# A change to a kernel

A Trainium2 kernel in raw Bass. Each change is traced through the code before it is run; then its result is given, and at the end why.

## The inputs

From the reference program:

~~~python
D_MODEL = 2048
BATCH = 1
SEQ = 256
DEPTH = 1
DEC_BATCH = 8
DEC_SEQ = 1
PAST_LEN = 2048
PAGE_SIZE = 128
A_HEADS = 4
A_DK = 128
A_DV = 128
A_WIDTH = A_HEADS * A_DV
B_HEADS = 8
B_DK = 128
B_DV = 128
B_WIDTH = B_HEADS * B_DV
C_BLOCKS = 8
C_WIDTH = 512
C_BLOCK = C_WIDTH // C_BLOCKS
RG_C = 8.0
CONV_W = 4
MIX_WIDTH = A_WIDTH + B_WIDTH + C_WIDTH
D_FF = -(-8 * D_MODEL // (3 * 256)) * 256
CHUNK = 64
NORM_EPS = 1e-6
L2_EPS = 1e-6
IN_SIZES = (A_HEADS * A_DK, A_HEADS * A_DK, A_WIDTH, A_WIDTH,
            B_HEADS * B_DK, B_HEADS * B_DK, B_WIDTH, B_WIDTH,
            B_HEADS, B_HEADS,
            C_WIDTH, C_WIDTH)
IN_TOTAL = sum(IN_SIZES)
kernel_name = "hybrid_hgrn2_gdn_rglru_decode_step"
~~~

The reference program's inputs, by name, type and shape:

~~~text
x_prompt: float32 [1, 256, 2048]
x_sample: float32 [8, 1, 2048]
state_hgrn: float32 [1, 8, 4, 128, 128]
state_gdn: float32 [1, 8, 8, 128, 128]
state_gdn_conv: float32 [1, 8, 3, 3072]
state_rglru_h: float32 [1, 8, 512]
state_rglru_conv: float32 [1, 8, 3, 512]
ln_mix_pre: float32 [1, 2048]
ln_mix_post: float32 [1, 2048]
ln_ffn_pre: float32 [1, 2048]
ln_ffn_post: float32 [1, 2048]
w_in: float32 [1, 2048, 7184]
w_out: float32 [1, 2048, 2048]
a_lb_logits: float32 [1, 512]
a_norm: float32 [1, 128]
b_conv_w: float32 [1, 4, 3072]
b_A_log: float32 [1, 8]
b_dt_bias: float32 [1, 8]
b_norm: float32 [1, 128]
c_conv_w: float32 [1, 4, 512]
c_conv_b: float32 [1, 512]
c_wa: float32 [1, 8, 64, 64]
c_ba: float32 [1, 512]
c_wx: float32 [1, 8, 64, 64]
c_bx: float32 [1, 512]
c_lam: float32 [1, 512]
w_gate: float32 [1, 2048, 5632]
w_up: float32 [1, 2048, 5632]
w_down: float32 [1, 5632, 2048]
~~~

## The kernel

This version passes the check below. Parts that the changes do not touch are left out, as marked.

~~~python
from contextlib import ExitStack
from math import log
import concourse.bass as bass
from concourse import mybir
F32 = mybir.dt.float32
F32R = mybir.dt.float32r
ALU = mybir.AluOpType
ACT = mybir.ActivationFunctionType
AX = mybir.AxisListType
ds = bass.ds
P = 128
L = 256
NB = 8
T = L + NB
# ... lines 15 to 26 left out
LEVELS = 7
CONVW = 4
XW = 3 + L + NB * CONVW
# ... lines 30 to 48 left out
def hybrid_layer(nc, x_prompt, x_sample, state_hgrn, state_gdn, state_gdn_conv, state_rglru_h, state_rglru_conv,
# ... lines 50 to 54 left out
    with ExitStack() as ctx:
        at = [16640]
        place = {}
        def put(name, shape, dt=F32, offset=None):
            size = 4
            for s in shape[1:]:
                size *= s
            if offset is None:
                offset = at[0]
                at[0] += -(-size // 32) * 32
            assert offset + size <= 229368, (name, offset + size)
            place[name] = offset
            return nc.alloc_sbuf_tensor_at(name, [*shape], dt, offset=offset)
# ... lines 68 to 75 left out
        masks = put("masks", [P, 1 + LEVELS, P])
# ... lines 77 to 81 left out
        ident = masks[:, 0, :]
        eps = consts[:, 0:1]
        overlay = at[0]
# ... lines 85 to 92 left out
        hist_b = put("hist_b", [P, NB, 3, 24])
        gates = put("gates", [P, 6, 4, 4])
        sgates = put("sgates", [P, 2, 4, 16])
        lamc = put("lamc", [P, 2, 4])
# ... lines 97 to 102 stand in the diff
        nrm = put("nrm", [P, 2, 2, T])
        oT = put("oT", [P, 2, T])
        nwT = put("nwT", [P, 2, P])
        decay = put("decay", [P, 4, P])
        eb = put("eb", [P, 4, P])
        kb = put("kb", [P, 4, P])
# ... lines 109 to 112 left out
        QK = put("QK", [P, 4, P])
        TT = put("TT", [P, 4, P])
        u = put("u", [P, 4, P])
        Ss = put("Ss", [P, 16, P])
# ... lines 117 to 120 left out
        TM = rsv[:, 512:1024].rearrange("p (x t) -> p x t", x=4)
        lev = put("lev", [P, LEVELS, 512], offset=place["decay"])
        prod = sqv[:, 0:1024].rearrange("p (l t) -> p l t", l=8)
        attT = TT
        qA = u[:, :, :].rearrange("p (j c) t -> p j (c t)", j=2)
        q_s = small[:, 2, :]
        v_s = small[:, 4, :]
        bA = sqv[:, 0:512].rearrange("p (x t) -> p x t", x=4)
# ... lines 129 to 134 stand in the diff
        wbd = put("wbd", [P, 2, 4, P])
        xtok = [put("xtok0", [P, D], offset=place["kb"]), put("xtok1", [P, D], offset=place["sq"]),
                put("xtok2", [P, D], offset=place["AT"])]
        xn = put("xn", [P, 3, D], offset=place["cat_hi"])
        hF = put("hF", [P, KT, T], offset=place["cat_hi"])
        stage = put("stage", [P, 8, P], offset=place["nrm"])
        bab = put("bab", [16, T], offset=place["decay"])
        gw = put("gw", [P, KT, 16], offset=place["cat_hi"] + 12 * D)
        gw_hi = put("gw_hi", [P, KT, 16], F32R, offset=place["cat_hi"] + 12 * D + 1024)
        gw_lo = put("gw_lo", [P, KT, 16], F32R, offset=place["cat_hi"] + 12 * D + 2048)
        xss = put("xss", [P, 2, 3], offset=place["decay"] + 3840)
        gt = put("gt", [P, 3, 16], offset=place["decay"] + 2048)
        zz = put("zz", [P, 6, 28], offset=place["decay"] + 2304)
        sel = put("sel", [8, 2, 8, 8], offset=place["decay"] + 3072)
        bcA = put("bcA", [P, 8], offset=place["decay"] + 3648)
        bcD = put("bcD", [P, 8], offset=place["decay"] + 3680)
        gb = put("gb", [P, 2, 16], offset=place["decay"] + 3712)
        mixg = put("mixg", [P, KT, T], offset=place["decay"])
        rows = put("rows", [P, 4, P], offset=place["sq"])
        hid_hi = put("hid_hi", [P, FT, T], F32R, offset=overlay)
        hid_lo = put("hid_lo", [P, FT, T], F32R, offset=overlay + FT * T * 4)
        after = overlay + 2 * FT * T * 4
        sqo = put("sqo", [P, 2, 2, T], offset=after)
        sacc = put("sacc", [P, 2, T], offset=after + 32 * T)
        sgate = put("sgate", [P, 2, T], offset=after + 16 * T)
        hidF = put("hidF", [P, 2, T], offset=after + 24 * T)
        ffg = put("ffg", [P, KT, T], offset=place["act_lo"])
        ytok = put("ytok", [P, 3, D], offset=overlay)
        ps = ctx.enter_context(nc.psum_tensor("ps", [P, 8, 512], F32))
        def acc(par):
            return ps[:, 2 * par:2 * par + 2, 0:T]
        def quad(bank):
            return ps[:, bank, :].rearrange("p (x t) -> p x t", x=4)
# ... lines 168 to 192 left out
        mx = {n: sem("mx_" + n) for n in (
# ... lines 194 to 202 left out
            "kb",
# ... lines 204 to 209 left out
            "at",
# ... lines 211 to 224 left out
            "oc",
            "ks",
            "qkp",
# ... lines 228 to 233 stand in the diff
            "osq",
            "oss",
            "oln",
# ... lines 237 to 243 left out
        a_ = {n: sem("ha_" + n) for n in (
# ... lines 245 to 257 left out
            "at",
# ... lines 259 to 282 left out
        def _(sp):
# ... lines 284 to 288 left out
            def load(c, slot, src, first=False):
                if not first:
                    sp.wait_ge(lo_done, c - RING + 1)
                sp.dma_start(raw[:, slot], src).then_inc(raw_in[slot], 16)
# ... lines 293 to 317 left out
            sp.dma_start(bcA[:, :], b_A_log.broadcast_to([P, 8])).then_inc(bc_in, 16)
            sp.dma_start(bcD[:, :], b_dt_bias.broadcast_to([P, 8])).then_inc(bc_in, 16)
# ... lines 320 to 347 left out
            for q in range(4):
                cols = slice(512 * q, 512 * q + 512)
                for t, n in enumerate((P, P, NB)):
                    dst = y_prompt[0, t * P:(t + 1) * P, cols] if t < 2 else y_sample[:, 0, cols]
# ... lines 352 to 355 left out
                    sp.dma_start(dst, ytok[0:n, t, cols]).then_inc(y_out, 16)
            sp.wait_ge(y_out, 16 * 12)
        @block.gpsimd
        def _(pool):
# ... lines 360 to 388 left out
            def history(n, slot, tile0, is_c=False):
                if not isinstance(n, int) or n > 0:
                    pool.wait_ge(conv_done, n)
                hv = params[:, C_HIST:C_HIST + 96].rearrange("p (b j k) -> p b j k", j=3, k=4) if is_c else hist_b
                wv = params[:, C_CONV:C_CONV + 16].rearrange("p (j k) -> p j k", k=4) if is_c else \
                    params[:, B_CONV:B_CONV + 96].rearrange("p (j k) -> p j k", k=24)
                for t in range(2):
                    dst = xraw[:, slot, t, 3 + L:XW].rearrange("p (b j) -> p b j", j=CONVW)
                    src = hv[:, :, :, ds(tile0 + t, 1)].rearrange("p b j o -> p b (j o)")
                    pool.tensor_copy(dst[:, :, 0:3], src).then_inc(hist_in, 1)
# ... lines 399 to 402 left out
            def states(n, k, src):
                if not isinstance(n, int) or n > 0:
                    pool.wait_ge(mx["st"], 64 * n)
                settled()
                for j in range(2):
# ... lines 408 to 414 stand in the diff
                    pool.dma_start(dst_s[0, :, ds(2 * k + j, 1)].rearrange("b o d e -> d (b o) e"),
                                   Ss[:, 8 * j:8 * j + 8, :]).then_inc(mx["st"], 16)
                    pool.dma_start(dst_p[0, 0, ds(2 * k + j, 1)].rearrange("o d e -> d (o e)"),
                                   S[:, j, 1, :]).then_inc(mx["st"], 16)
            def b_mixer(n, between=None):
                states(n, n, state_gdn)
                pool.wait_ge(mx["dec"], n + 1)
                pool.tensor_tensor(decay[:, :, :], decay[:, :, :],
                                   upper[:, :].unsqueeze(1).broadcast_to([P, 4, P]), ALU.mult).then_inc(mx["cau"], 1)
                pool.wait_ge(mx["at"], 2 * n + 2)
                for l in range(2, LEVELS + 1):
# ... lines 426 to 431 left out
                    pool.tensor_tensor(AL, AT[:, :, :], masks[:, l, :].unsqueeze(1).broadcast_to([P, 4, P]),
# ... lines 433 to 440 left out
            for w, src in enumerate((c_wa, c_wx)):
                for h in range(2):
                    pool.dma_start(wbd[64 * h:64 * h + 64, w, :, 64 * h:64 * h + 64],
                                   src[0, h:8:2].rearrange("n i j -> i n j")).then_inc(wbd_in, 16)
# ... lines 445 to 465 left out
            for b in range(NB):
                src = rows[24 * b:24 * b + 24, 1] if b < 5 else rows[24 * (b - 5):24 * (b - 5) + 24, 2]
                pool.dma_start(o_gconv_s[0, b, 2].rearrange("(k p) -> k p", p=P), src).then_inc(tl_out, 16)
# ... lines 469 to 478 left out
        def _(pe):
# ... lines 480 to 499 left out
            pe.transpose(ps[:, 6, 0:112], stage[0:112, 0], ident[0:112, 0:112]).then_inc(par0_pe, 1)
# ... lines 501 to 522 left out
            def turn_x(q):
# ... lines 524 to 527 left out
                for k in range(4):
                    last = pe.transpose(ps[:, TURN_BANKS[q % 3], k * P:k * P + n],
                                        xtok[t][0:n, (k0 + k) * P:(k0 + k) * P + P], ident[0:n, 0:n])
# ... lines 531 to 545 left out
            def turn_gates():
                pe.wait_ge(st_dve, 7)
                for t in range(3):
                    n = P if t < 2 else NB
                    last = pe.transpose(ps[0:n, 6, 16 * t:16 * t + 16], bab[0:16, t * P:t * P + n], ident[0:16, 0:16])
                last.then_inc(st_pe, 1)
            def gating():
                pe.wait_ge(st_dve, 31)
                g2 = gt[:, 0:2, 8:16]
# ... lines 555 to 560 stand in the diff
                    if not isinstance(n, int) or n > 0:
                        pe.wait_ge(mx["ors"], n)
                    for i in range(4):
                        last = pe.matmul(ps[:, 4 + i, 0:T], ones[:, :], sq[:, i], start=True, stop=True)
                    last.then_inc(mx["ss"], 1)
                if hp == 3:
                    pe.wait_ge(mx["ln"], n + 1)
                    pe.wait_ge(mx["pair"], 2 * n + 2)
                    for x in range(4):
                        pe.matmul(ps[:, 4, x * P:x * P + P], pair[:, F_G, x:x + 1].broadcast_to([P, P]), upper[:, :],
                                  start=True, stop=True)
                    for x in range(4):
                        pe.matmul(ps[:, 5, x * P:x * P + P], pair[:, F_BETA, x:x + 1].broadcast_to([P, P]), ident,
                                  start=True, stop=True)
                    for x in range(4):
                        last = pe.transpose(ps[:, 7, x * P:x * P + P],
                                            qkv[:, 2, x // 2, (x % 2) * P:(x % 2) * P + P], ident)
                    last.then_inc(mx["bc"], 1)
                if hp == 5:
                    pe.wait_ge(mx["nrm"], 2 * n + 2)
                    for x in range(4):
                        last = pe.transpose(ps[:, 6, x * P:x * P + P],
                                            nrm[:, 1, x // 2, (x % 2) * P:(x % 2) * P + P], ident)
                    last.then_inc(mx["tr"], 1)
                if 7 <= hp <= 10:
# ... lines 586 to 588 left out
                    for x in range(4 * hp - 28, 4 * hp - 24):
                        last = pe.matmul(ps[:, 7, 2 * x:2 * x + 2], Ss[:, x, :],
                                         nrm[:, :, x // 8, L + x % 8], start=True, stop=True)
                    if hp == 10:
                        last.then_inc(mx["ks"], 1)
                if hp == 6:
                    pe.wait_ge(mx["kb"], n + 1)
                    pe.wait_ge(mx["eb"], n + 1)
                    pe.wait_ge(mx["d"], 2 * n + 2)
                    for x in range(4):
                        kn = nrm[:, 1, x // 2, (x % 2) * P:(x % 2) * P + P]
                        pe.matmul(ps[:, 4, x * P:x * P + P], kn, kb[:, x, :], start=True, stop=True)
# ... lines 601 to 606 stand in the diff
                if 12 <= hp <= 23:
                    l = 2 + (hp - 12) // 2
                    if hp % 2 == 0:
                        pe.wait_ge(mx["al"], 6 * n + l - 1)
                        pe.wait_ge(mx["t"], 12 * n + 2 * l - 3)
                        for x in range(4):
                            last = pe.matmul(ps[:, 4, x * P:x * P + P], AL[:, x, :], TM[:, x, :], start=True, stop=True)
                        last.then_inc(mx["x"], 1)
                    else:
                        pe.wait_ge(mx["xc"], 6 * n + l - 1)
                        for x in range(4):
                            last = pe.matmul(ps[:, 5, x * P:x * P + P], XM[:, x, :], TT[:, x, :], start=True, stop=True)
                        if l == LEVELS - 1:
                            for x in range(4):
# ... lines 621 to 636 stand in the diff
                        pe.matmul(ps[:, 4, j * P:j * P + P], TT[:, 2 * j, :], vb[:, 2 * j, :], start=True, stop=True)
                    for j in range(2):
                        last = pe.matmul(ps[:, 5, j * P:j * P + P], kbe[:, 2 * j + 1, :], TT[:, 2 * j + 1, :],
# ... lines 640 to 647 left out
                if hp == 26:
                    pe.wait_ge(mx["s1c"], n + 1)
                    for j in range(2):
                        o = ps[:, 4, 256 + j * P:256 + j * P + P]
                        pe.matmul(o, TT[:, 2 * j + 1, :], vb[:, 2 * j + 1, :], start=True, stop=False)
                        last = pe.matmul(o, nwT[:, j, :], S[:, j, 0, :], start=False, stop=True)
                    last.then_inc(mx["u1"], 1)
                if hp == 27:
# ... lines 656 to 659 left out
                    for x in range(4):
                        o = ps[:, 6, x * P:x * P + P]
                        last = pe.matmul(o, u[:, x, :], QK[:, x, :], start=True, stop=(x % 2 == 0))
# ... lines 663 to 673 left out
            def a_step(hp, n, k):
                if hp == 8:
                    pe.wait_ge(a_["wp"], 2 * k + 1)
                    pe.wait_ge(mx["ors"], n)
                    for x in range(4):
                        pe.transpose(ps[:, 6, x * P:x * P + P], kend_f[:, x, :], ident)
                    for x in range(4):
# ... lines 681 to 705 stand in the diff
                    pe.matmul(ps[:, b0, 0:P], nrm[:, 0, x // 2, t], qA[:, x // 2, t], start=True, stop=True)
                    for l in range(1, LEVELS + 1):
                        w = lev[:, l - 1, x * P:x * P + P]
                        last = pe.matmul(ps[:, b0 + l // 4, (l % 4) * P:(l % 4) * P + P], w, w, start=True, stop=True)
                    last.then_inc(a_["at"], 1)
                if 24 <= hp <= 26:
                    if hp == 24:
                        pe.wait_ge(a_["pr"], 8 * k + 8)
                    for x in range((0, 6, 11)[hp - 24], (6, 11, 16)[hp - 24]):
                        last = pe.matmul(ps[:, 7, x:x + 1], Ss[:, x, :], q_s[:, x:x + 1], start=True, stop=True)
# ... lines 716 to 803 left out
            pe.transpose(ps[0:80, 6, 3 * P:4 * P], tc[:, 0:80], ident).then_inc(tl_pe, 1)
# ... lines 805 to 870 left out
        def _(act):
            def A(out, in_, f=ACT.Copy, **kw):
                return act.activation(out, in_, f, **kw)
# ... lines 874 to 931 left out
            def evac_conv(g, par, n, slot, tail, tile0):
                acc_ready(g)
                act.wait_ge(hist_in, 4 * n + 4)
                A(xraw[:, slot, :, 3:3 + L], acc(par)[:, :, 0:L]).then_inc(raw_q, 1)
                new = xraw[:, slot, :, 3 + L:XW].rearrange("p t (b j) -> p t b j", j=CONVW)[:, :, :, 3]
                A(new, acc(par)[:, :, L:T]).then_inc(raw_q, 1)
                A(tail[:, 0:11, ds(tile0, 2)], acc(par)[:, :, L - 3:T].rearrange("p t k -> p k t"))\
                    .then_inc(drained[par], 1)
            def silu_conv(n, which, f=ACT.Silu):
                act.wait_ge(conv_done, n + 1)
                A(qkv[:, which, :, 0:L], conv[:, :, 0:L], f).then_inc(silu_done, 1)
                A(qkv[:, which, :, L:T], conv[:, :, L + 3:CW:CONVW], f).then_inc(silu_done, 1)
# ... lines 944 to 949 stand in the diff
                last.then_inc(mx["sdec"], 1)
            def b_step(pos, n):
                first = isinstance(n, int) and n == 0
# ... lines 953 to 965 left out
                if pos == 2:
                    act.wait_ge(mx["d"], 2 * n + 1)
                    A(eb[:, :, :], quad(4), ACT.Exp).then_inc(mx["eb"], 1)
                if pos == 3:
                    act.wait_ge(mx["d"], 2 * n + 2)
                    A(decay[:, :, :], decay[:, :, :], ACT.Exp).then_inc(mx["dec"], 1)
                if 6 <= pos <= 11:
# ... lines 973 to 978 stand in the diff
                        act.wait_ge(mx["pair"], 2 * n + 2)
                    decay_states(n, pos - 6, spair[:, 0, :])
                if pos == 12:
                    act.wait_ge(mx["u0"], n + 1)
                    A(u[:, 0:4:2, :], quad(4)[:, 0:2]).then_inc(mx["u0c"], 1)
                    A(nwT[:, :, :], quad(5)[:, 0:2], scale=-1.0).then_inc(mx["u0c"], 1)
                    act.wait_ge(mx["s1"], n + 1)
                    A(S[:, :, 0, :], quad(6)[:, 0:2]).then_inc(mx["s1c"], 1)
                if pos == 13:
                    act.wait_ge(mx["u1"], n + 1)
                    A(u[:, 1:4:2, :], quad(4)[:, 2:4]).then_inc(mx["u1c"], 1)
                finish(pos, n)
            def finish(pos, n):
                if pos == 13:
                    act.wait_ge(mx["so"], n + 1)
                    A(oT[:, :, 0:L], ps[:, 6, :].rearrange("p (j t) -> p j t", j=2)).then_inc(mx["oc"], 1)
# ... lines 995 to 1004 left out
            def a_step(pos, n, k):
                if pos == 0:
# ... lines 1007 to 1009 left out
                    A(nrm[:, 1], qkv[:, 1], ACT.Abs).then_inc(a_["ln"], 1)
                    act.wait_ge(a_["ln"], 3 * k + 1)
                    A(nrm[:, 1], nrm[:, 1], ACT.Exp, scale=-1.0).then_inc(a_["ln"], 1)
                    act.wait_ge(a_["ln"], 3 * k + 2)
                    A(nrm[:, 1], nrm[:, 1], ACT.Ln, bias=1.0).then_inc(a_["ln"], 1)
                if pos == 1:
                    act.wait_ge(a_["lf"], 2 * k + 1)
                    A(small[:, 0, :].rearrange("p (j b) -> p j b", j=2), nrm[:, 1, :, L:T], ACT.Exp).then_inc(a_["fs"], 1)
                    act.wait_ge(a_["lf"], 2 * k + 2)
                    A(nrm[:, 0], nrm[:, 0], ACT.Exp).then_inc(a_["k"], 1)
                if pos in (3, 5):
                    h = slice(0, 4) if pos == 3 else slice(4, 7)
                    act.wait_ge(a_["d"], 14 * k + (8 if pos == 3 else 14))
                    A(lev[:, h], lev[:, h], ACT.Exp).then_inc(a_["e"], 1)
                if pos == 2:
                    act.wait_ge(a_["b"], 4 * k + 4)
                    for x in range(4):
                        A(kend_f[:, x, :], bA[:, x, :], ACT.Exp, scale=-1.0, bias=bA[:, x, P - 1:P]).then_inc(a_["ex"], 1)
                    A(nwT[:, :, :], bA[:, 1:4:2, :], ACT.Exp).then_inc(a_["ex"], 1)
                    A(small[:, 1, 0:4], bA[:, :, P - 1], ACT.Exp).then_inc(a_["ex"], 1)
                if pos == 4:
# ... lines 1031 to 1036 stand in the diff
                        act.wait_ge(a_["fs"], k + 1)
                    decay_states(n, pos - 4, small[:, 0, :])
                if pos == 12:
                    act.wait_ge(mx["s1"], n + 1)
                    A(S[:, :, 0, :], quad(4)[:, 0:2]).then_inc(mx["s1c"], 1)
                finish(pos, n)
            def round_(r, kind, prev, mixer):
                for pos in range(SLOTS):
# ... lines 1045 to 1059 left out
                    if kind == "b" and pos in (6, 10, 14):
                        if not isinstance(r, int) or r > 0:
                            act.wait_ge(mx["nrm"], 2 * r)
                            if pos == 14:
                                act.wait_ge(mx["us"], 6 * r)
# ... lines 1065 to 1080 left out
            def free_qkv(r, q):
                n = r - 1
                if n < B_ROUNDS:
                    act.wait_ge(mx["nrm"], 2 * n + 2)
                    if q == 2:
                        act.wait_ge(mx["us"], 6 * n + 6)
# ... lines 1087 to 1121 left out
            def rg_step(pos):
# ... lines 1123 to 1125 left out
                if pos == 1:
# ... lines 1127 to 1132 left out
                    for t in range(4):
                        A(ca[:, t], nrm[:, t // 2, t % 2], ACT.Exp, scale=lamc[:, 0, t:t + 1]).then_inc(c_["a"], 1)
                    for t in range(4):
                        A(cth[:, t], nrm[:, t // 2, t % 2], ACT.Tanh, scale=lamc[:, 1, t:t + 1]).then_inc(c_["a"], 1)
# ... lines 1137 to 1156 left out
            def out_norm(n, bank):
                act.wait_ge(o_pe, n + 1)
                A(rbc[:, :], ps[:, bank, 0:T], ACT.Ln, scale=1.0 / D, bias=eps).then_inc(o_r, 1)
# ... lines 1160 to 1220 left out
        def _(dve):
            mul, add, sub = ALU.mult, ALU.add, ALU.subtract
            tt, stt, tsc = dve.tensor_tensor, dve.scalar_tensor_tensor, dve.tensor_scalar
            def lo(c, slot):
                dve.wait_ge(hi_done, c + 1)
                tt(w_lo[:, slot], raw[:, slot], w_hi[:, slot].bitcast(F32), sub).then_inc(lo_done, 1)
            for i, (t, n) in enumerate(((2, NB), (0, P), (1, P))):
# ... lines 1228 to 1233 left out
            for q in range(4):
                if q < AHEAD:
                    lo(q, q)
                for k in range(4 * q, 4 * q + 4):
                    dve.wait_ge(xn_hi, k + 1)
                    stt(act_lo[:, k], ps[:, 2 + k % 4, 0:T], params[:, G_MIX_PRE + k:G_MIX_PRE + k + 1],
                        act_hi[:, k].bitcast(F32), mul, sub).then_inc(xn_lo, 1)
            dve.wait_ge(gw_s, 1)
            tt(gw_lo[:, :, :], gw[:, :, :], gw_hi[:, :, :].bitcast(F32), sub).then_inc(gw_s, 1)
            def parameters():
                dve.wait_ge(st_pe, 1)
                dve.tensor_copy(params[:, 112:PCOLS], ps[:, 6, 112:PCOLS]).then_inc(st_dve, 1)
                hv = hist_b[:, :, :, :].rearrange("p b j k -> p (b j k)")
                dve.tensor_copy(hv[:, 0:512], ps[:, 7, :]).then_inc(st_dve, 1)
                dve.tensor_copy(hv[:, 512:576], ps[:, 4, 0:64]).then_inc(st_dve, 1)
# ... lines 1249 to 1254 stand in the diff
                dve.wait_ge(raw_pe, q + 1)
                dve.tensor_copy(xT[:, k0:k0 + 4, t * P:t * P + n], quad(TURN_BANKS[q % 3])[:, :, 0:n])\
                    .then_inc(raw_cp, 1)
            def gating():
# ... lines 1259 to 1265 left out
                tt(z, gt[:, :, 8:16], bcD[:, :].unsqueeze(1).broadcast_to([P, 3, 8]), add)
# ... lines 1267 to 1273 left out
                link(tsc(zz[:, 2, :], zz[:, 1, :], 2.0, None, add))
# ... lines 1275 to 1278 left out
                for c in SERIES[1:-1]:
                    link(stt(zz[:, 4, :], zz[:, 4, :], c, zz[:, 3, :], add, mul))
                link(stt(zz[:, 4, :], zz[:, 4, :], 1.0, zz[:, 2, :], add, mul))
# ... lines 1282 to 1297 left out
            def gating_table():
                dve.wait_ge(st_act, 11)
                gbv = gb[:, :, :].rearrange("p a (c k j) -> p a c k j", c=2, k=4)
                for c in range(2):
                    gv = gates[:, :, :, c:4:2]
                    dve.tensor_copy(gv[:, F_B], gbv[:, 0, c])
                    tt(gv[:, F_KEND], gbv[:, 1, c], gbv[:, 0, c], sub).then_inc(st_dve, 1)
# ... lines 1305 to 1332 left out
            def b_step(pos, n):
# ... lines 1334 to 1340 left out
                if pos == 1:
                    dve.wait_ge(mx["rs"], n + 1)
                    rv = rs[:, :, :].rearrange("p (a j) t -> p a j t", a=2)
                    stt(nrm[:, 0], qkv[:, 0], float(P) ** -0.5, rv[:, 0], mul, mul).then_inc(mx["nrm"], 1)
                    tt(nrm[:, 1], qkv[:, 1], rv[:, 1], mul).then_inc(mx["nrm"], 1)
                if pos == 2:
                    dve.wait_ge(mx["bc"], n + 1)
                    dve.wait_ge(mx["pair"], 2 * n + 2)
                    dve.wait_ge(mx["nrm"], 2 * n + 2)
                    tt(decay[:, :, :], quad(4), up4(F_B), sub).then_inc(mx["d"], 1)
                    dve.wait_ge(mx["d"], 2 * n + 1)
                    tsc(decay[:, :, :], decay[:, :, :], 0.0, None, ALU.min).then_inc(mx["d"], 1)
                    kn = nrm[:, 1, :, 0:L]
                    tt(kb[:, :, :].rearrange("p (j c) t -> p j (c t)", j=2), kn,
                       ps[:, 5, :].rearrange("p (j t) -> p j t", j=2), mul).then_inc(mx["kb"], 1)
                    tt(vb[:, :, :], quad(7), up4(F_BETA), mul).then_inc(mx["tm"], 1)
                    dve.wait_ge(mx["tr"], n + 1)
                    tt(k_end[:, :, :], quad(6), up4(F_KEND), mul).then_inc(mx["tm"], 1)
                    tt(kbe[:, :, :], quad(6), up4(F_BETAEXP), mul).then_inc(mx["tm"], 1)
                if pos == 3:
                    dve.wait_ge(mx["eb"], n + 1)
                    tt(eb[:, :, :].rearrange("p (j c) t -> p j (c t)", j=2), nrm[:, 0, :, 0:L],
                       eb[:, :, :].rearrange("p (j c) t -> p j (c t)", j=2), mul).then_inc(mx["qe"], 1)
                    tt(small[:, 0, :].rearrange("p (j b) -> p j b", j=2), nrm[:, 0, :, L:T], nrm[:, 1, :, L:T], mul)\
                        .then_inc(mx["qkp"], 1)
                if pos == 4:
                    dve.wait_ge(mx["g"], n + 1)
                    dve.wait_ge(mx["cau"], n + 1)
                    tt(AT[:, :, :], quad(4), decay[:, :, :], mul).then_inc(mx["at"], 1)
                    dve.wait_ge(mx["at"], 2 * n + 1)
                    m1 = masks[:, 1, :].unsqueeze(1).broadcast_to([P, 4, P])
                    tt(AL, AT[:, :, :], m1, mul).then_inc(mx["qe"], 1)
                    dve.wait_ge(mx["qe"], 2 * n + 2)
                    tt(TT[:, :, :], ident.unsqueeze(1).broadcast_to([P, 4, P]), AL, sub).then_inc(mx["tt"], 1)
# ... lines 1375 to 1389 stand in the diff
                    kq = ps[:, 7, 0:32].rearrange("p (x two) -> p x two", two=2)
                    n5 = 6 * n
                    tt(small[:, 2, :], kq[:, :, 1], spair[:, 0, :], mul).then_inc(mx["us"], 1)
                    tt(small[:, 4, :], kq[:, :, 0], spair[:, 0, :], mul).then_inc(mx["us"], 1)
                    dve.tensor_copy(small[:, 5, :], ps[:, 7, 32:48]).then_inc(mx["us"], 1)
                    dve.wait_ge(mx["us"], n5 + 1)
                    v_s = qkv[:, 2, :, L:T]
                    j2 = lambda a: a.rearrange("p (j b) -> p j b", j=2)
                    tt(j2(small[:, 2, :]), v_s, j2(small[:, 2, :]), sub).then_inc(mx["us"], 1)
# ... lines 1399 to 1409 stand in the diff
                    after(mx["st"], 64 * n)
# ... lines 1411 to 1422 stand in the diff
                dve.wait_ge(mx["og"], 2 * n + 1)
                tt(oT[:, :, :], oT[:, :, :], qkv[:, 3], mul).then_inc(mx["og"], 1)
                dve.wait_ge(mx["og"], 2 * n + 2)
                dve.tensor_copy(cat_hi[:, ds(tile0, 2)], oT[:, :, :]).then_inc(mx["ohi"], 1)
                dve.wait_ge(mx["ohi"], n + 1)
                tt(cat_lo[:, ds(tile0, 2)], oT[:, :, :], cat_hi[:, ds(tile0, 2)].bitcast(F32), sub)\
                    .then_inc(mx["olo"], 1)
            def a_step(pos, n, k):
                if pos == 0:
                    dve.wait_ge(mx["so"], n)
                    dve.wait_ge(a_["ln"], 3 * k + 3)
                    dve.tensor_copy(qA, qkv[:, 0, :, 0:L]).then_inc(a_["q"], 1)
                    dve.tensor_copy(q_s.rearrange("p (j b) -> p j b", j=2), qkv[:, 0, :, L:T]).then_inc(a_["q"], 1)
                    dve.tensor_copy(v_s.rearrange("p (j b) -> p j b", j=2), qkv[:, 2, :, L:T]).then_inc(a_["q"], 1)
                    stt(nrm[:, 1], qkv[:, 1], 0.0, nrm[:, 1], ALU.min, sub).then_inc(a_["lf"], 1)
                    dve.wait_ge(a_["lf"], 2 * k + 1)
                    tt(nrm[:, 0], nrm[:, 1], qkv[:, 1], sub).then_inc(a_["lf"], 1)
# ... lines 1440 to 1445 stand in the diff
                    two = lambda a: a.rearrange("p (j c) t -> p j (c t)", j=2)
                    tt(two(kend_f), two(kend_f), nrm[:, 0, :, 0:L], mul).then_inc(a_["wp"], 1)
                    dve.wait_ge(a_["q"], 3 * k + 3)
                    tt(nwT[:, :, :], nwT[:, :, :], qA[:, :, P:L], mul).then_inc(a_["wp"], 1)
                if pos in (1, 2, 3):
                    dve.wait_ge(a_["b"], 4 * k + 4)
                    for l in ((0, 1, 2), (3, 4), (5, 6))[pos - 1]:
                        m = 1 << l
                        v = lambda a: a.rearrange("p (n h m) -> p n h m", h=2, m=m)
                        bv = v(sqv[:, 0:512])
                        mid = bv[:, :, 0, m - 1:m].broadcast_to([P, 256 // m, m])
# ... lines 1457 to 1463 stand in the diff
                    dve.wait_ge(a_["q"], 3 * k + 3)
                    for l in ((0,), (1, 2), (3, 4), (5, 6))[pos - 4]:
                        m = 1 << l
                        h = lambda a: a.rearrange("p (n h m) -> p n h m", h=2, m=m)
                        for half, src in ((0, nrm[:, 0]), (1, qA)):
                            for_j = lev[:, l].rearrange("p (j n h m) -> p j n h m", j=2, h=2, m=m)[:, :, :, half]
                            sv = src[:, :, 0:L].rearrange("p j (n h m) -> p j n h m", h=2, m=m)[:, :, :, half]
                            tt(for_j, for_j, sv, mul).then_inc(a_["w"], 1)
                if pos in (8, 9, 10, 11):
                    x = pos - 8
                    b0 = 4 + 2 * (x % 2)
                    dve.wait_ge(a_["at"], 4 * k + x + 1)
                    if x:
                        dve.wait_ge(a_["rd"], 4 * k + x)
                    for h in range(2):
                        tt(prod[:, 4 * h:4 * h + 4], quad(b0 + h), masks[:, 4 * h:4 * h + 4, :], mul)\
                            .then_inc(a_["pr"], 1)
                    dve.wait_ge(a_["pr"], 8 * k + 2 * x + 2)
                    dve.tensor_reduce(attT[:, x, :], prod.rearrange("p l t -> p t l"), AX.X, ALU.add)\
                        .then_inc(a_["rd"], 1)
                if pos == 13:
                    dve.wait_ge(mx["so"], n + 1)
                    dve.wait_ge(mx["st"], 64 * n)
                    for j in range(2):
                        stt(S[:, j, 1, :], S[:, j, 0, :], small[:, 1, 2 * j + 1:2 * j + 2], quad(5)[:, 2 + j],
                            mul, add).then_inc(mx["s2"], 1)
# ... lines 1490 to 1534 left out
            def add_squares(n, k):
# ... lines 1536 to 1538 left out
                tt(sacc[:, :, :], sacc[:, :, :], sqo[:, k % 2], add).then_inc(o_acc, 1)
            def rg_step(pos):
                if pos == 1:
# ... lines 1542 to 1545 left out
                    stt(cm[:, :, :], cm[:, :, :], 1.0, cth[:, :, :], add, mul).then_inc(c_["x"], 1)
                if pos == 3:
# ... lines 1548 to 1557 left out
                    tt(sq[:, :, L:T], ca[:, :, L:T], h0, mul).then_inc(c_["h"], 1)
                    dve.wait_ge(c_["h"], 2)
                    tt(sq[:, :, L:T], sq[:, :, L:T], cm[:, :, L:T], add).then_inc(c_["h"], 1)
# ... lines 1561 to 1566 left out
                    tt(cat_lo[:, 12:16], cm[:, :, :], cat_hi[:, 12:16].bitcast(F32), sub).then_inc(c_["lo"], 1)
# ... lines 1568 to 1591 left out
            def residual(t):
                h = slice(t, t + 2)
                tt(mixg[:, h], mixg[:, h], rbc[:, :].unsqueeze(1).broadcast_to([P, 2, T]), mul).then_inc(o_h, 1)
                dve.wait_ge(o_h, t + 1)
                tt(xT[:, h], xT[:, h], mixg[:, h], add).then_inc(o_h, 1)
# ... lines 1597 to 1606 left out
            def gate_scale(g, used, par=0):
# ... lines 1608 to 1610 left out
                tt(sgate[:, :, :], acc(par), rbc[:, :].unsqueeze(1).broadcast_to([P, 2, T]), mul).then_inc(drained[0], 1)
# ... lines 1612 to 1621 left out
            def hid_lo_(g):
                dve.wait_ge(ff_hi, g + 1)
                tt(hid_lo[:, ds(2 * g, 2)], hidF[:, :, :], hid_hi[:, ds(2 * g, 2)].bitcast(F32), sub).then_inc(nz_lo, 1)
            for i in range(1, 4):
# ... lines 1626 to 1628 left out
                tt(hF[:, 0:4], hF[:, 0:4], hF[:, 4 * i:4 * i + 4], add).then_inc(nz_acc, 1)
# ... lines 1630 to 1668 left out
            def scale(i):
                h = slice(2 * i, 2 * i + 2)
                tt(ffg[:, h], ffg[:, h], rbc[:, :].unsqueeze(1).broadcast_to([P, 2, T]), mul).then_inc(o_y, 1)
# ... lines 1672 to 1704 left out
~~~

## The check

Each version is built for the chip and then run in the instruction-level simulator with its race detector on. The run must end, and the outputs must be finite and agree with the reference within bounds. A version can fail by a data race, a semaphore race, a deadlock, NaN or inf, wrong values, a read of memory that it has not written, or a refusal by the build. The simulator fills memory that was never written with NaN and refuses most reads of bytes that still belong to an earlier tile.

## Change 1, to the kernel above

~~~diff
--- before.py
+++ after.py
@@ -97,6 +97,7 @@
         pair = put("pair", [P, 6, 4])
         spair = put("spair", [P, 2, 16])
         small = put("small", [P, 6, 16])
+        pick = put("pick", [P, 4])
         S = put("S", [P, 2, 2, P])
         sq = put("sq", [P, 4, T])
         rs = put("rs", [P, 4, T])
@@ -129,6 +130,14 @@
         kend_f = sqv[:, 512:1024].rearrange("p (x t) -> p x t", x=4)
         v_tm = rsv[:, 0:512].rearrange("p (x t) -> p x t", x=4)
         ke_tm = rsv[:, 512:1024].rearrange("p (x t) -> p x t", x=4)
+        k_rows = [put("kz_b", [P, 4, 8, 4], F32R, offset=place["decay"]),
+                  put("kz_a", [P, 4, 8, 4], F32R, offset=place["QK"])]
+        u_rows = [put("uz_b", [P, 4, 8, 4], F32R, offset=place["decay"] + 512),
+                  put("uz_a", [P, 4, 8, 4], F32R, offset=place["QK"] + 512)]
+        k_st = [put("kst_b", [P, P], F32R, offset=place["decay"] + 1024),
+                put("kst_a", [P, P], F32R, offset=place["QK"] + 1024)]
+        u_mv = [put("umv_b", [P, 4, P], F32R, offset=place["kb"]),
+                put("umv_a", [P, 4, P], F32R, offset=place["hist_b"])]
         ca = put("ca", [P, 4, T], offset=place["decay"])
         cth = put("cth", [P, 4, T], offset=place["decay"] + 4 * 4 * T)
         cm = put("cm", [P, 4, T], offset=place["decay"] + 8 * 4 * T)
@@ -228,6 +237,11 @@
             "qk",
             "us",
             "sdec",
+            "kz",
+            "uz",
+            "rw",
+            "kr",
+            "um",
             "ub",
             "sn",
             "os",
@@ -408,7 +422,7 @@
                     pool.dma_start(Ss[:, 8 * j:8 * j + 8, :],
                                    src[0, :, ds(2 * k + j, 1)].rearrange("b o d e -> d (b o) e")).then_inc(mx["ld"], 16)
             def store(n, k, dst_s, dst_p):
-                pool.wait_ge(mx["sn"], 16 * n + 16)
+                pool.wait_ge(mx["sn"], 4 * n + 4)
                 pool.wait_ge(mx["s2"], 2 * n + 2)
                 settled()
                 for j in range(2):
@@ -555,6 +569,22 @@
                 pe.matmul(ps[:, 6, 64:80], upper[:, :], g2, start=True, stop=True)
                 pe.matmul(ps[:, 6, 80:96], ones[:, :], g2, start=True, stop=True)
                 pe.matmul(ps[:, 6, 128:256], ones[0:8, :], sel[:, :, :, :], start=True, stop=True).then_inc(st_pe, 1)
+            def turn_rows(n, a, bank):
+                pe.wait_ge(mx["kz"], 2 * n + 2)
+                pe.wait_ge(mx["uz"], 2 * n + 2)
+                for z, src in enumerate((k_rows[a], u_rows[a])):
+                    last = pe.transpose(ps[:, bank, z * P:z * P + P],
+                                        src[:, :, :, :].bitcast(F32).rearrange("p g s i -> p (g s i)"), ident)
+                last.then_inc(mx["rw"], 1)
+            def outer(n, a, g):
+                if g == 0:
+                    pe.wait_ge(mx["kr"], n + 1)
+                    pe.wait_ge(mx["um"], n + 1)
+                else:
+                    pe.wait_ge(mx["sn"], 4 * n + g)
+                rows_g = slice(32 * g, 32 * g + 12)
+                pe.matmul(ps[:, 7, :], k_st[a][rows_g, :], u_mv[a][rows_g, :, :], start=True, stop=True)\
+                    .then_inc(mx["ub"], 1)
             def b_step(hp, n):
                 if hp == 1:
                     pe.wait_ge(mx["sq"], n + 1)
@@ -601,6 +631,9 @@
                         last = pe.matmul(ps[:, 5, x * P:x * P + P], kn,
                                          nrm[:, 0, x // 2, (x % 2) * P:(x % 2) * P + P], start=True, stop=True)
                     last.then_inc(mx["g"], 1)
+                if hp == 14:
+                    pe.wait_ge(mx["us"], 6 * n + 5)
+                    turn_rows(n, 0, 7)
                 if hp == 11:
                     pe.wait_ge(mx["qkp"], n + 1)
                     pe.matmul(ps[:, 7, 32:48], ones[:, :], small[:, 0, :], start=True, stop=True).then_inc(mx["qk"], 1)
@@ -621,16 +654,8 @@
                                 last = pe.matmul(ps[:, 6, x * P:x * P + P], TT[:, x, :], XM[:, x, :],
                                                  start=True, stop=True)
                         last.then_inc(mx["p"], 1)
-                if hp in (15, 17, 19, 21):
-                    i = (hp - 15) // 2
-                    pe.wait_ge(mx["us"], 6 * n + 5)
-                    if i:
-                        pe.wait_ge(mx["sn"], 16 * n + 4 * i)
-                    for x in range(4):
-                        last = pe.matmul(ps[:, 7, x * P:x * P + P],
-                                         small[:, 3, 4 * i + x:4 * i + x + 1].broadcast_to([P, P]), ident,
-                                         start=True, stop=True)
-                    last.then_inc(mx["ub"], 1)
+                if hp in (16, 18, 20, 22):
+                    outer(n, 0, (hp - 16) // 2)
                 if hp == 24:
                     pe.wait_ge(mx["t"], 12 * n + 12)
                     for j in range(2):
@@ -681,25 +706,18 @@
                         last = pe.transpose(ps[:, 7, x * P:x * P + P],
                                             qkv[:, 2, x // 2, (x % 2) * P:(x % 2) * P + P], ident)
                     last.then_inc(a_["tr"], 1)
+                    turn_rows(n, 1, 4)
                 if hp in (10, 12, 14, 16):
-                    i = (hp - 10) // 2
-                    if i:
-                        pe.wait_ge(mx["sn"], 16 * n + 4 * i)
-                    else:
+                    if hp == 10:
                         pe.wait_ge(a_["tm"], 2 * k + 2)
-                    for x in range(4):
-                        y = 4 * i + x
-                        last = pe.matmul(ps[:, 7, x * P:x * P + P],
-                                         v_s[:, y:y + 1].broadcast_to([P, P]), ident,
-                                         start=True, stop=True)
-                    last.then_inc(mx["ub"], 1)
+                    outer(n, 1, (hp - 10) // 2)
                 if hp in (16, 18, 20, 22):
                     x = (hp - 16) // 2
                     b0 = 4 + 2 * (x % 2)
                     if x == 0:
                         pe.wait_ge(a_["w"], 14 * k + 14)
                     if x == 1:
-                        pe.wait_ge(mx["sn"], 16 * n + 16)
+                        pe.wait_ge(mx["sn"], 4 * n + 4)
                     if x >= 2:
                         pe.wait_ge(a_["pr"], 8 * k + 2 * x - 2)
                     t = slice((x % 2) * P, (x % 2) * P + P)
@@ -944,6 +962,9 @@
             def evac_plain(g, par, which, f):
                 acc_ready(g)
                 A(qkv[:, which], acc(par), f).then_inc(drained[par], 1)
+            def stationary(n, a, bank):
+                act.wait_ge(mx["rw"], n + 1)
+                A(k_st[a][:, :], ps[:, bank, 0:P]).then_inc(mx["kr"], 1)
             def decay_states(n, i, factor):
                 for x in range(4 * i, 4 * i + 4):
                     last = A(Ss[:, x, :], Ss[:, x, :], scale=factor[:, x:x + 1])
@@ -973,6 +994,8 @@
                     l = pos - 4
                     act.wait_ge(mx["x"], 6 * n + l - 1)
                     A(XM, quad(4)).then_inc(mx["xc"], 1)
+                if pos == 7:
+                    stationary(n, 0, 7)
                 if 6 <= pos <= 9:
                     if pos == 6:
                         act.wait_ge(mx["ks"], n + 1)
@@ -1031,6 +1054,7 @@
                     act.wait_ge(a_["tr"], k + 1)
                     A(v_tm, quad(7)).then_inc(a_["tm"], 1)
                     A(ke_tm, quad(6)).then_inc(a_["tm"], 1)
+                    stationary(n, 1, 4)
                 if 4 <= pos <= 7:
                     if pos == 4:
                         act.wait_ge(mx["ld"], 32 * n + 32)
@@ -1249,6 +1273,7 @@
                 for i in range(3):
                     dve.memset(small[:, i, :], 0.0).then_inc(st_dve, 1)
                 dve.wait_ge(st_dve, 3)
+                dve.tensor_reduce(pick[:, :], ident.rearrange("p (a i) -> p i a", i=4), AX.X, ALU.add)
             def residual_copy(q):
                 t, k0 = q // 4, 4 * (q % 4)
                 n = P if t < 2 else NB
@@ -1375,15 +1400,8 @@
                     dve.wait_ge(mx["tt"], n + 1)
                     dve.transpose(TM, TT[:, :, :]).then_inc(mx["t"], 1)
                     tt(QK[:, :, :], quad(5), decay[:, :, :], mul).then_inc(mx["at"], 1)
-                if 6 <= pos <= 11:
-                    l = pos - 4
-                    dve.wait_ge(mx["p"], 6 * n + l - 1)
-                    if l == LEVELS - 1:
-                        tt(TM, TM, quad(6), sub).then_inc(mx["t"], 1)
-                    tt(TT[:, :, :], TT[:, :, :], quad(5), sub).then_inc(mx["t"], 1)
-                    if l < LEVELS - 1:
-                        dve.wait_ge(mx["t"], 12 * n + 2 * l - 2)
-                        dve.transpose(TM, TT[:, :, :]).then_inc(mx["t"], 1)
+                    dve.wait_ge(mx["at"], 2 * n + 2)
+                    split_k(n, 0, nrm[:, 1, :, L:T])
                 if pos == 6:
                     dve.wait_ge(mx["ks"], n + 1)
                     dve.wait_ge(mx["qk"], n + 1)
@@ -1399,11 +1417,23 @@
                     dve.wait_ge(mx["us"], n5 + 4)
                     tt(small[:, 3, :], small[:, 2, :], spair[:, 1, :], mul).then_inc(mx["us"], 1)
                     dve.wait_ge(mx["us"], n5 + 5)
+                    split_u(n, 0, small[:, 3, :])
                     tt(small[:, 5, :], small[:, 5, :], small[:, 3, :], mul).then_inc(mx["us"], 1)
                     dve.wait_ge(mx["us"], n5 + 6)
                     tt(oT[:, :, L:T], j2(small[:, 4, :]), j2(small[:, 5, :]), add).then_inc(mx["os"], 1)
-                if 7 <= pos <= 10:
-                    state_update(n, pos - 7, nrm[:, 1])
+                if 6 <= pos <= 11:
+                    l = pos - 4
+                    dve.wait_ge(mx["p"], 6 * n + l - 1)
+                    if l == LEVELS - 1:
+                        tt(TM, TM, quad(6), sub).then_inc(mx["t"], 1)
+                    tt(TT[:, :, :], TT[:, :, :], quad(5), sub).then_inc(mx["t"], 1)
+                    if l < LEVELS - 1:
+                        dve.wait_ge(mx["t"], 12 * n + 2 * l - 2)
+                        dve.transpose(TM, TT[:, :, :]).then_inc(mx["t"], 1)
+                if pos == 7:
+                    moving(n, 0, 7)
+                if 8 <= pos <= 11:
+                    state_update(n, pos - 8)
                 if pos == 13:
                     dve.wait_ge(mx["so"], n + 1)
                     dve.wait_ge(mx["s1c"], n + 1)
@@ -1411,12 +1441,29 @@
                     for j in range(2):
                         stt(S[:, j, 1, :], S[:, j, 0, :], pair[:, F_EEND, 2 * j + 1:2 * j + 2],
                             quad(5)[:, 2 + j], mul, add).then_inc(mx["s2"], 1)
-            def state_update(n, i, k_f):
+            def by_group(a):
+                return a.rearrange("p j (h i) -> p j h i", h=2)
+            def split_columns(n, dst, src, twice, once, name):
+                d = dst[:, :, :, :].rearrange("p (j h) s i -> p j h s i", j=2)
+                f = dst[:, :, :, :].bitcast(F32).rearrange("p (j h) s i -> p j h s i", j=2)
+                for t in twice:
+                    last = dve.tensor_copy(d[:, :, :, t], by_group(src))
+                last.then_inc(mx[name], 1)
+                dve.wait_ge(mx[name], 2 * n + 1)
+                tt(f[:, :, :, once], by_group(src), f[:, :, :, 0], sub).then_inc(mx[name], 1)
+            def split_k(n, a, src):
+                split_columns(n, k_rows[a], src, (0, 1), 2, "kz")
+            def split_u(n, a, src):
+                split_columns(n, u_rows[a], src.rearrange("p (j b) -> p j b", j=2), (0, 2), 1, "uz")
+            def moving(n, a, bank):
+                dve.wait_ge(mx["rw"], n + 1)
+                tt(u_mv[a][:, :, :], ps[:, bank, P:2 * P].unsqueeze(1).broadcast_to([P, 4, P]),
+                   pick[:, :].unsqueeze(2).broadcast_to([P, 4, P]), mul).then_inc(mx["um"], 1)
+            def state_update(n, i):
                 dve.wait_ge(mx["sdec"], 4 * n + i + 1)
                 dve.wait_ge(mx["ub"], 4 * n + i + 1)
-                for x in range(4 * i, 4 * i + 4):
-                    stt(Ss[:, x, :], ps[:, 7, (x % 4) * P:(x % 4) * P + P],
-                        k_f[:, x // 8, L + x % 8:L + x % 8 + 1], Ss[:, x, :], mul, add).then_inc(mx["sn"], 1)
+                g = slice(4 * i, 4 * i + 4)
+                tt(Ss[:, g, :], Ss[:, g, :], quad(7), add).then_inc(mx["sn"], 1)
             def finish(n, tile0, gain):
                 dve.wait_ge(mx["ors"], n + 1)
                 stt(oT[:, :, :], oT[:, :, :], params[:, gain:gain + 1], rs[:, 0:2], mul, mul).then_inc(mx["og"], 1)
@@ -1440,6 +1487,12 @@
                     for x in range(4):
                         dve.tensor_tensor_scan(bA[:, x, :], ones[:, :], nrm[:, 1, x // 2, (x % 2) * P:(x % 2) * P + P],
                                                0.0, mul, add).then_inc(a_["b"], 1)
+                if pos == 2:
+                    split_k(n, 1, nrm[:, 0, :, L:T])
+                    dve.wait_ge(a_["q"], 3 * k + 3)
+                    split_u(n, 1, v_s)
+                if pos == 4:
+                    moving(n, 1, 4)
                 if pos == 3:
                     dve.wait_ge(a_["ex"], 6 * k + 6)
                     dve.wait_ge(a_["k"], k + 1)
@@ -1457,7 +1510,7 @@
                         tt(v(lev[:, l])[:, :, 0], mid, bv[:, :, 0], sub).then_inc(a_["d"], 1)
                         tt(v(lev[:, l])[:, :, 1], bv[:, :, 1], mid, sub).then_inc(a_["d"], 1)
                 if 5 <= pos <= 8:
-                    state_update(n, pos - 5, nrm[:, 0])
+                    state_update(n, pos - 5)
                 if pos in (4, 5, 6, 7):
                     dve.wait_ge(a_["e"], 2 * k + (1 if pos < 6 else 2))
                     dve.wait_ge(a_["k"], k + 1)
~~~

### Trace

1. Hunks in order.
- `pick` [P,4], 32 bytes more SBUF.
- New F32R names: `kz_b`, `uz_b`, `kst_b` at `decay`+0/512/1024; `kz_a`, `uz_a`, `kst_a` at `QK`+0/512/1024; `umv_b` on `kb`; `umv_a` on `hist_b`.
- Semaphores `kz`, `uz`, `rw`, `kr`, `um`.
- Pool `store`: `sn` wait becomes 4n+4.
- PE `turn_rows` (two transposes) and `outer` (one matmul into bank 7).
- PE b: hp 14 `turn_rows(n,0,7)`; hp 16..22 `outer` replaces the broadcast matmuls.
- PE a: hp 8 `turn_rows(n,1,4)`; hp 10..16 `outer`; `sn` wait 4n+4.
- ACT `stationary`, at b pos 7 (bank 7) and a pos 4 (bank 4).
- DVE reduce writes `pick`.
- DVE b: level block moves below the pos 6 block; `split_k` at pos 4, `split_u` at pos 6, `moving` at pos 7, `state_update` at 8..11.
- DVE helpers; `state_update` becomes one add.
- DVE a: splits at pos 2, `moving` at pos 4.

2. Sizes. Each of kz, uz, kst is 128 floats, 512 bytes; together 1536 of the 2048 bytes of `decay` or `QK`. `umv` is 2048 bytes: `kb` has 2048, `hist_b` has 8·3·24·4 = 2304. All fit.

3. Counts. `kz` and `uz` get two increments per round, one on the last copy and one on the subtract; PE waits 2n+2. `rw`, `kr`, `um` get one each. `ub` gets four per round from `outer`, `sn` four from `state_update`. The waits `4n+g`, `4n+4`, `4n+i+1` agree: n=0 gives sn 1,2,3 for g=1,2,3; n=1 gives 5,6,7. Both mixers use the same n and the same counts per round.

4. Which bytes do the splits write? `k_rows` is [P, g=4, s=8, i=4]; column = 32g+4s+i. `split_k` uses `twice=(0,1)`, `once=2`, so s = 0,1,2. `split_u` uses (0,2) and 1, the same three. Columns 32g..32g+11 are written; s = 3..7 are not.

5. What does `turn_rows` read? `src[:, :, :, :].bitcast(F32).rearrange("p g s i -> p (g s i)")` covers all 128 columns, so also s = 3..7, never written under `kz_*`/`uz_*`. Those bytes were last written as `decay` (ACT Exp, pool mask) in b, and in a as `QK` by the last b round's `tt(QK[:, :, :], quad(5), decay...)`. They hold finite values. These are raw overlays placed by `alloc_sbuf_tensor_at`, not pool tiles, but the check refuses a read of bytes that still belong to an earlier tile. The new names are separate tensors, and no printed line writes their s = 3..7 part. The first such read is PE b hp 14 at n=0: `kz_b` bytes 48..127 of each 128-byte group were last written through `decay`. This happens on every schedule.

6. Would the stale rows reach the result if the read were allowed? After the transpose they sit on PSUM partitions 32g+12..32g+31. `stationary` and `moving` copy them into `k_st`, `u_mv`. `outer` reads `slice(32*g, 32*g+12)` only. The values would not be affected; the fault is the read itself.

7. Arithmetic of `outer`. Row 4s+i of group g: k rows are hi, hi, lo; u rows are hi, lo, hi. `pick[p,i]` = sum over a of ident[p,4a+i] = 1 when p%4 = i. `u_mv[p,x,:]` keeps row p only for x = p%4. Output column block x sums over s: hi·hi + hi·lo + lo·hi for sample 4g+x. g = 2j+h, sample x = 8j+4h+i = 4g+i, matching `Ss[:, 4i:4i+4]`. The output is [128, 512] fp32, one bank. Row starts 0/32/64/96 are the positions the Trainium skill, "TensorE: Matmul & The Clock Gate", allows. Different row tiles write bank 7, but each after g = 0 waits `sn`, after the previous one completed.

8. `split_columns` operand. The subtract writes `f[:, :, :, once]`, the F32 bitcast view of an F32R tensor. Its consumer is an F32 transpose, not an F32R matmul; `k_st` and `u_mv`, the matmul operands, are written as F32R by ACT and DVE. Each access pattern has partition plus three free dims. The wait `2n+1` on the last copy orders the read of s=0, since DVE runs in order and the increment fires on completion. `moving` has one PSUM input. No printed line is illegal for its engine.

9. `pick` ordering. The reduce carries no `then_inc`. Its read in `moving` comes on the same engine much later, after many DVE instructions and waits on later DVE increments, such as `kz`. Whether `ident` is loaded before `parameters()` is in lines left out.

10. b overlay on `decay`. `split_k` writes after `dve.wait_ge(mx["at"], 2n+2)`, the completion of the `QK` read of `decay`; the `AT` read is covered by 2n+1. Pool's write precedes `cau`. `kst_b` is written by ACT after `rw`, which follows `kz`. Next round's `tt(decay...)` waits `bc`, issued by PE after all `outer` matmuls and the transposes; MATMULs complete in order. `umv_b` on `kb`: PE read `kb` at hp 6, before `rw`.

11. b bank 7. hp 14 overwrites columns 0..255 after `us` ≥ 6n+5, which covers the three reads of `kq` and columns 32..48 (increments 1..3). Then `stationary` on ACT and `moving` on DVE both wait only `rw` ≥ n+1 and both read bank 7, columns 0..127 and 128..255, all partitions. The Trainium skill, "PSUM — Partial Sum Buffer", counts two engines reading one bank and quadrant as a collision. No printed wait orders the two: `moving` does not wait `kr`. At b pos 7, DVE has just waited `p` 6n+2 (hp 13), and ACT waits `x` 6n+2 (hp 14); neither links the two readers. This is a possible bank conflict, later than step 5's read. `outer` g=0 waits `kr` and `um`, closing the write side.

12. Deadlock in b? PE hp 14 needs DVE pos 6's `us` and `uz`, now placed before the wait on `p`; these need `ks`, `qk` (hp 10, 11). DVE pos 7: the level block waits `p` 6n+2 and `moving` waits `rw`. Correction to step 11: pos 6 (l=2) waits `p` 6n+1 from hp 13, pos 7 (l=3) waits 6n+2 from hp 15; hp 15 needs `xc` from ACT pos 7, issued before `stationary`. hp 16 `outer` needs `um` from pos 7, available. hp 18 needs `sn` from pos 8, after `p` from hp 17. No cycle. The ACT/DVE reads remain unordered.

13. a round. `split_k` at pos 2 reads `nrm[:, 0, :, L:T]`, which ACT turns into Exp in place and signals with `a_["k"]`. The first printed wait on `a_["k"]` is at pos 3; pos 2 shows none before the split, and pos 1 waits only `a_["b"]`. This is an unordered ACT write against a DVE read, a data race, but a rounds appear after the b rounds (`free_qkv` uses `n < B_ROUNDS`). Bank 4 is again read by both ACT and DVE after `rw`.

14. Weighing. The first event, certain on every schedule, is the hp 14 transpose at n=0 reading columns last written as `decay`. It depends on the ownership check applying across raw overlays. If the read is let through, the bank 7 double read and the missing `a_["k"]` wait follow as races. A pass needs all three to go unflagged. The forecast is a refused read of bytes belonging to an earlier tensor, with a data race second.

Verdict before the run: it reads memory that it has not written, or goes out of bounds (chance of passing: 8 in 100).

### Result

The version failed with a data race.

~~~text
PsumBankConflict: PSUM bank conflict (core 0): DVE READ(ps) and the earlier Activation READ(ps) both use PSUM bank 7, partitions 0-31, and nothing orders them: the earlier instruction is Activation instruction #99 and engine DVE is only synchronized with Activation instructions through #98.
Prior Instruction I-8565 : ACT Activation wait:S[mx_rw]>=1 out=[dt.float32r@kst_b_99_set:[[128, 128], [1, 128]]] in=[dt.float32@ps_set+3584:[[4096, 128], [1, 128]], 0, 1, 0] func=ActivationFunctionType.Copy  update:S[mx_kr]++1
Current Instruction I-10286 : DVE TensorTensor wait:S[mx_rw]>=1 out=[dt.float32r@umv_b_101_set:[[512, 128], [1, 512]]] in=[dt.float32@ps_set+3712:[[4096, 128], [0, 4], [1, 128]], dt.float32@pick_76_set:[[4, 128], [1, 4], [0, 128]]] op=AluOpType.mult  update:S[mx_um]++1
~~~

## Trying a fix

Step 11 found this: Activation #99, `stationary`, and the DVE TensorTensor of `moving` both wait only `mx_rw`>=1 and read bank 7 (ps+3584 and ps+3712), so DVE knows Activation only through #98. Bank 4 in `a_step` repeats it. Step 13's missing `a_["k"]` wait needs mending too. One engine should do both reads.

~~~diff
--- before.py
+++ after.py
@@ -963,7 +963,4 @@
                 acc_ready(g)
                 A(qkv[:, which], acc(par), f).then_inc(drained[par], 1)
-            def stationary(n, a, bank):
-                act.wait_ge(mx["rw"], n + 1)
-                A(k_st[a][:, :], ps[:, bank, 0:P]).then_inc(mx["kr"], 1)
             def decay_states(n, i, factor):
                 for x in range(4 * i, 4 * i + 4):
@@ -995,6 +992,4 @@
                     act.wait_ge(mx["x"], 6 * n + l - 1)
                     A(XM, quad(4)).then_inc(mx["xc"], 1)
-                if pos == 7:
-                    stationary(n, 0, 7)
                 if 6 <= pos <= 9:
                     if pos == 6:
@@ -1055,5 +1050,4 @@
                     A(v_tm, quad(7)).then_inc(a_["tm"], 1)
                     A(ke_tm, quad(6)).then_inc(a_["tm"], 1)
-                    stationary(n, 1, 4)
                 if 4 <= pos <= 7:
                     if pos == 4:
@@ -1458,4 +1452,5 @@
             def moving(n, a, bank):
                 dve.wait_ge(mx["rw"], n + 1)
+                dve.tensor_copy(k_st[a][:, :], ps[:, bank, 0:P]).then_inc(mx["kr"], 1)
                 tt(u_mv[a][:, :, :], ps[:, bank, P:2 * P].unsqueeze(1).broadcast_to([P, 4, P]),
                    pick[:, :].unsqueeze(2).broadcast_to([P, 4, P]), mul).then_inc(mx["um"], 1)
@@ -1488,8 +1483,4 @@
                         dve.tensor_tensor_scan(bA[:, x, :], ones[:, :], nrm[:, 1, x // 2, (x % 2) * P:(x % 2) * P + P],
                                                0.0, mul, add).then_inc(a_["b"], 1)
-                if pos == 2:
-                    split_k(n, 1, nrm[:, 0, :, L:T])
-                    dve.wait_ge(a_["q"], 3 * k + 3)
-                    split_u(n, 1, v_s)
                 if pos == 4:
                     moving(n, 1, 4)
@@ -1497,4 +1488,7 @@
                     dve.wait_ge(a_["ex"], 6 * k + 6)
                     dve.wait_ge(a_["k"], k + 1)
+                    split_k(n, 1, nrm[:, 0, :, L:T])
+                    dve.wait_ge(a_["q"], 3 * k + 3)
+                    split_u(n, 1, v_s)
                     two = lambda a: a.rearrange("p (j c) t -> p j (c t)", j=2)
                     tt(two(kend_f), two(kend_f), nrm[:, 0, :, 0:L], mul).then_inc(a_["wp"], 1)
~~~

Both reads of each transposed bank now stand in DVE order, so no second engine touches it, and `kr` still rises once per round before `outer`. The a splits follow the existing `a_["k"]` wait and still precede PE's hp 8 need, so no new wait between engines can close a cycle. The run stopped in the first b round, so overlay races on `hist_b` or `QK`, or a numeric fault, may still be hidden. A pass is likelier than not. Chance of passing: 72 in 100.

The patched version passed the check.

The pass confirms that one engine's order over both reads cures the reported conflict on bank 7. The pair on bank 4 in `a_step`, which no message reported, is put in order the same way. The patched version was not run on a chip. It gives up ACT's share of the row copies: DVE now makes `k_st`. "no second engine touches it" is false: PE writes each bank; no second engine reads it before `outer`. Calling the `a_["k"]` wait "missing" guesses at left-out lines, and no run tested that move alone.

## Why change 1 failed

The Trainium skill, "PSUM — Partial Sum Buffer", gives the rule: two engines on one bank × quadrant collide, read against read and at disjoint columns too. On a chip an overlap in time ends with status 1004 and mostly wrong read data; whether these two overlap there is not run.

Before the change, bank 7's broadcast rows had one reader: DVE in `state_update`.

The trace in hindsight. Step 11 found the pair but called it "a possible bank conflict". No printed wait orders the two reads, and the message confirms that nothing does. The order is missing on every schedule, and a skill rule makes the pair a conflict; it belonged first. Step 11 also took `p` 6n+2 from hp 13; it comes from hp 15, as step 12 corrects.

Step 5 went wrong: it took "the check refuses a read of bytes that still belong to an earlier tile" as certain for this transpose, though the check says only that it refuses most such reads. Step 6 repeated the error with "the fault is the read itself". Step 14 still ranked the finding first as certain. The run went past that transpose, and the patched version keeps it.

Step 13's "a data race" is also too firm: `a_step` prints no `a_["k"]` wait before that `split_k`, but a wait in lines left out may order it. The patched version places the splits after the wait, so its pass does not settle whether the old place raced.

To carry over. When two engines access PSUM in raw Bass, as when one semaphore increment releases both an ACT and a DVE reader, compare their banks and quadrants rather than their columns: with a shared bank × quadrant, one access must be ordered after the other's completion, directly or through a chain of waits, or, for two reads, one engine can do both. Rank such an unordered pair above a fault that depends on unstated checker behaviour.
